# A change to a kernel

A Trainium2 kernel in Tile for eight cores. Each change is traced through the code before it is run; then its result is given, and at the end why.

## The inputs

From the reference program:

~~~python
D_MODEL = 1024
BATCH = 1
SEQ = 1024
DEPTH = 1
CHUNK = 64
N_PREV_CHUNKS = 8
BAND_CHUNKS = N_PREV_CHUNKS + 1
N_HEADS = 16
HEAD_DIM = 64
D_ATTN = N_HEADS * HEAD_DIM
D_CONV = D_MODEL
CONV_WIDTH = 3
MAX_REL = 256
D_FF = 4 * D_MODEL
N_BRANCHES = 2
EPS = 1e-6
NEG_INF = -1e30
kernel_name = "chunk_causal_hybrid_attn_shortconv_block"
_drawn_inputs = setup_float32
def setup_float32(seed: int = 0) -> dict:
    key = jax.random.key(0)
    ks = jax.random.split(key, 20)
    f32 = jnp.float32
    d_in = 3 * D_ATTN + 3 * D_CONV
    return {
        "x": jax.random.normal(ks[0], (BATCH, SEQ, D_MODEL), f32),
        "norm1_g": 1.0 + 0.05 * jax.random.normal(ks[1], (D_MODEL,), f32),
        "w_in": jax.random.normal(ks[2], (D_MODEL, d_in), f32) * D_MODEL ** -0.5,
        "q_norm_g": 1.0 + 0.05 * jax.random.normal(ks[3], (HEAD_DIM,), f32),
        "k_norm_g": 1.0 + 0.05 * jax.random.normal(ks[4], (HEAD_DIM,), f32),
        "rel_bias": 0.5 * jax.random.normal(ks[5], (N_HEADS, 2 * MAX_REL + 1), f32),
        "conv_w": jax.random.normal(ks[6], (CONV_WIDTH, D_CONV), f32) * CONV_WIDTH ** -0.5,
        "conv_b": 0.02 * jax.random.normal(ks[7], (D_CONV,), f32),
        "w_attn_proj": jax.random.normal(ks[8], (D_ATTN, D_MODEL), f32) * D_ATTN ** -0.5,
        "w_conv_proj": jax.random.normal(ks[9], (D_CONV, D_MODEL), f32) * D_CONV ** -0.5,
        "w_gate": jax.random.normal(ks[10], (D_MODEL, N_BRANCHES * D_MODEL), f32) * D_MODEL ** -0.5,
        "b_gate": 0.02 * jax.random.normal(ks[11], (N_BRANCHES * D_MODEL,), f32),
        "w_out": jax.random.normal(ks[12], (D_MODEL, D_MODEL), f32) * D_MODEL ** -0.5,
        "norm2_g": 1.0 + 0.05 * jax.random.normal(ks[13], (D_MODEL,), f32),
        "w_up": jax.random.normal(ks[14], (D_MODEL, D_FF), f32) * D_MODEL ** -0.5,
        "w_down": jax.random.normal(ks[15], (D_FF, D_MODEL), f32) * D_FF ** -0.5,
    }
def setup_float32(seed=0):
    import zlib
    import numpy as np
    out = dict(_drawn_inputs(seed))
    spreads = {}
    factors = {'q_norm_g': 8.0, 'k_norm_g': 8.0, 'conv_b': 5.523, 'b_gate': 8.0}
    for name, (base, spread) in spreads.items():
        noise = np.random.default_rng([zlib.crc32(name.encode()), seed]).standard_normal(out[name].shape)
        drawn = base * np.exp(spread * noise) if base else spread * noise
        out[name] = __import__('jax').numpy.asarray(drawn.astype(out[name].dtype))
    for name, factor in factors.items():
        out[name] = (out[name] * factor).astype(out[name].dtype)
    return out
def setup_inputs():
    return {k: jnp.asarray(v).astype(jnp.bfloat16) for k, v in setup_float32(0).items()}
~~~

## The kernel

This version passes the check below.

~~~python
import concourse.bass as bass
from concourse import mybir
from concourse.masks import make_identity
from concourse.kernels.custom_comms.mesh import (
    tile_mesh_allgather_device,
    tile_mesh_alltoall_device,
)
AF = mybir.ActivationFunctionType
ALU = mybir.AluOpType
BF = mybir.dt.bfloat16
F32 = mybir.dt.float32
GROUPS = [list(range(8))]
EPS = 1e-6
NEG = -1e30
def input_shard_spec():
    every = ("core_a", "core_b", "hbm")
    return {
        "rel_bias": (every, None),
        "conv_w": (None, every),
        "conv_b": (every,),
    }
def kernel(tc, ins, outs):
    nc = tc.nc
    x, w_in = ins["x"][0], ins["w_in"]
    out = outs[0][0]
    with (
        tc.sbuf_pool(name="const", bufs=1) as cp,
        tc.sbuf_pool(name="work", bufs=2) as wp,
        tc.sbuf_pool(name="weights", bufs=10) as wc,
        tc.psum_pool(name="ps", bufs=2) as ps,
    ):
        xts = []
        def load_x(i):
            t = wp.tile([128, 1024], BF, name=f"xt{i}", tag="xt", bufs=4)
            nc.sync.dma_start(out=t[:], in_=x[i * 128:(i + 1) * 128, :])
            xts.append(t)
        for i in range(4):
            load_x(i)
        pid = nc.sync.partition_id()
        ppid = nc.gpsimd.partition_id()
        win = cp.tile([128, 6, 8, 128], BF, name="win")
        def load_win(j):
            nc.sync.dma_start(
                out=win[:, j],
                in_=w_in[:, bass.ds(pid * 128 + j * 1024, 128)].rearrange("(k p) c -> p k c", p=128),
            )
        load_win(0)
        load_win(1)
        load_win(2)
        for i in range(4, 8):
            load_x(i)
        for j in range(3, 6):
            load_win(j)
        x_own = cp.tile([128, 1024], BF, name="x_own")
        nc.sync.dma_start(out=x_own[:], in_=x[bass.ds(pid * 128, 128), :])
        def chunk(src):
            t = wc.tile([128, 4096], BF, name="wch", tag="wch")
            p, a, b = src.shape
            v = t[:].rearrange("p (a b) -> p a b", a=a)
            nc.sync.dma_start(out=v, in_=src)
            return v
        def small(src, shape, name):
            t = cp.tile(shape, BF, name=name)
            nc.gpsimd.dma_start(out=t[:], in_=src)
            return t
        g1b = small(ins["norm1_g"][:].rearrange("(k p) -> p k", p=128), [128, 8], "g1b")
        rbs = cp.tile([2, 640], BF, name="rbs")
        nc.gpsimd.dma_start(out=rbs[:, 0:384], in_=ins["rel_bias"][:, 129:513])
        qkb = cp.tile([128, 2], BF, name="qkb")
        for h in range(2):
            nc.gpsimd.dma_start(out=qkb[h * 64:(h + 1) * 64, 0:1], in_=ins["q_norm_g"][:].unsqueeze(1))
            nc.gpsimd.dma_start(out=qkb[h * 64:(h + 1) * 64, 1:2], in_=ins["k_norm_g"][:].unsqueeze(1))
        cwb = small(ins["conv_w"][:, :].rearrange("w c -> c w"), [128, 3], "cwb")
        cbb = small(ins["conv_b"][:].unsqueeze(1), [128, 1], "cbb")
        bgb = small(ins["b_gate"][:].rearrange("(k p) -> p k", p=128), [128, 16], "bgb")
        g2b = small(ins["norm2_g"][:].rearrange("(k p) -> p k", p=128), [128, 8], "g2b")
        ident = cp.tile([128, 128], BF, name="ident")
        make_identity(nc, ident[:])
        bones = cp.tile([128, 128], BF, name="bones")
        nc.gpsimd.memset(bones[:], 0.0)
        nc.gpsimd.memset(bones[0:64, 0:64], 1.0 / 64)
        nc.gpsimd.memset(bones[64:128, 64:128], 1.0 / 64)
        eps = cp.tile([128, 1], F32, name="eps")
        nc.gpsimd.memset(eps[:], EPS)
        cw = cp.tile([128, 3], F32, name="cw")
        nc.gpsimd.tensor_copy(out=cw[:], in_=cwb[:])
        cb = cp.tile([128, 1], F32, name="cb")
        nc.gpsimd.tensor_copy(out=cb[:], in_=cbb[:])
        bg_ = cp.tile([128, 16], F32, name="bg_")
        nc.gpsimd.tensor_copy(out=bg_[:], in_=bgb[:])
        gqk = cp.tile([128, 1], F32, name="gqk")
        nc.vector.tensor_scalar(out=gqk[:], in0=qkb[:, 0:1], scalar1=qkb[:, 1:2], scalar2=0.125,
                                op0=ALU.mult, op1=ALU.mult)
        nc.gpsimd.tensor_copy(out=rbs[:, 384:512], in_=rbs[:, 383:384].to_broadcast([2, 128]))
        rbd = nc.dram_tensor("rbd", [2, 512], BF)
        nc.gpsimd.dma_start(out=rbd[:, :], in_=rbs[:, 0:512])
        brev = cp.tile([128, 2, 384], BF, name="brev")
        for h in range(2):
            nc.gpsimd.dma_start(out=brev[:, h, :], in_=bass.AP(rbd, h * 512, [[1, 128], [1, 384]]))
        bias = cp.tile([128, 2, 640], BF, name="bias")
        nc.gpsimd.tensor_copy(out=bias[:, :, 256:640], in_=brev[:, :, ::-1])
        nc.gpsimd.tensor_copy(out=bias[:, :, 0:256], in_=brev[:, :, 383:384].to_broadcast([128, 2, 256]))
        nc.gpsimd.memset(bias[0:64, :, 576:640], NEG)
        nc.gpsimd.memset(bias[64:128, :, 0:64], NEG)
        hT = cp.tile([128, 8, 1024], BF, name="hT")
        def phase_a(i):
            junk = wp.tile([128, 1024], BF, name="junk", tag="junk", bufs=1)
            ss = wp.tile([128, 2], F32, name="ss", tag="ss", bufs=4)
            nc.scalar.activation(junk[:], xts[i][:], AF.Square, accum_out=ss[:, 0:1])
            nc.scalar.activation(ss[:, 1:2], ss[:, 0:1], AF.Ln, bias=eps[:], scale=1.0 / 1024)
            rs = wp.tile([128, 1], F32, name="rs", tag="rs", bufs=4)
            nc.scalar.activation(rs[:], ss[:, 1:2], AF.Exp, scale=-0.5)
            h = wp.tile([128, 1024], BF, name="h", tag="h", bufs=2)
            nc.vector.tensor_scalar(out=h[:], in0=xts[i][:], scalar1=rs[:], scalar2=None, op0=ALU.mult)
            tp = ps.tile([128, 8, 128], BF, name="tp", tag="tp", bufs=1)
            for k in range(8):
                nc.tensor.transpose(tp[:, k, :], h[:, k * 128:(k + 1) * 128], ident[:])
            nc.vector.tensor_tensor(out=hT[:, :, i * 128:(i + 1) * 128], in0=tp[:],
                                    in1=g1b[:].unsqueeze(2).to_broadcast([128, 8, 128]), op=ALU.mult)
        QT = [cp.tile([128, 1024], BF, name=f"QT{h}") for h in range(2)]
        nc.gpsimd.memset(QT[0][64:128, :], 0.0)
        nc.gpsimd.memset(QT[1][0:64, :], 0.0)
        KT = cp.tile([128, 1024], BF, name="KT")
        V = cp.tile([128, 8, 128], BF, name="V")
        def qk(j, th):
            ts = slice(th * 512, (th + 1) * 512)
            acc = ps.tile([128, 512], F32, name="acc", tag="acc")
            for k in range(8):
                nc.tensor.matmul(acc[:], lhsT=win[:, j, k, :], rhs=hT[:, k, ts], start=(k == 0), stop=(k == 7))
            sq = wp.tile([128, 512], BF, name="sq", tag="sq")
            nc.scalar.activation(sq[:], acc[:], AF.Square)
            ms = ps.tile([128, 512], F32, name="ms", tag="o", bufs=1)
            nc.tensor.matmul(ms[:], lhsT=bones[:], rhs=sq[:], start=True, stop=True)
            rB = wp.tile([128, 512], F32, name="rB", tag="f512", bufs=4)
            nc.scalar.activation(rB[:], ms[:], AF.Ln, bias=eps[:])
            nc.scalar.activation(rB[:], rB[:], AF.Exp, scale=-0.5)
            if j == 0:
                for h in range(2):
                    hp = slice(h * 64, (h + 1) * 64)
                    nc.vector.scalar_tensor_tensor(out=QT[h][hp, ts], in0=acc[hp, :], scalar=gqk[hp, :],
                                                   in1=rB[hp, :], op0=ALU.mult, op1=ALU.mult)
            else:
                nc.vector.tensor_tensor(out=KT[:, ts], in0=acc[:], in1=rB[:], op=ALU.mult)
        def v_half(th):
            acc = ps.tile([128, 4, 128], F32, name="acc", tag="acc")
            for b in range(4):
                t0 = (th * 4 + b) * 128
                for k in range(8):
                    nc.tensor.matmul(acc[:, b, :], lhsT=hT[:, k, t0:t0 + 128], rhs=win[:, 2, k, :],
                                     start=(k == 0), stop=(k == 7))
            nc.scalar.copy(V[:, th * 4:th * 4 + 4, :], acc[:])
        U = cp.tile([128, 1026], BF, name="U")
        nc.gpsimd.memset(U[:, 0:2], 0.0)
        snd_c = cp.tile([128, 8, 128], BF, name="snd_c")
        snd_a = cp.tile([128, 8, 128], BF, name="snd_a")
        rcv_c = cp.tile([128, 8, 128], BF, name="rcv_c")
        rcv_a = cp.tile([128, 8, 128], BF, name="rcv_a")
        def proj_T(j, th):
            acc = ps.tile([128, 512], F32, name="acc", tag="acc")
            for k in range(8):
                nc.tensor.matmul(acc[:], lhsT=win[:, j, k, :], rhs=hT[:, k, th * 512:(th + 1) * 512],
                                 start=(k == 0), stop=(k == 7))
            return acc
        def conv_u(th):
            cg = proj_T(4, th)
            cgs = wp.tile([128, 512], F32, name="cgs", tag="f512", bufs=4)
            nc.scalar.copy(cgs[:], cg[:])
            xc = proj_T(5, th)
            nc.vector.tensor_tensor(out=U[:, 2 + th * 512:2 + (th + 1) * 512], in0=xc[:], in1=cgs[:], op=ALU.mult)
        def conv_y(th):
            o = th * 512
            t1 = wp.tile([128, 512], F32, name="t1", tag="f512", bufs=4)
            nc.vector.tensor_scalar(out=t1[:], in0=U[:, o + 2:o + 514], scalar1=cw[:, 2:3], scalar2=cb[:],
                                    op0=ALU.mult, op1=ALU.add)
            nc.vector.scalar_tensor_tensor(out=t1[:], in0=U[:, o + 1:o + 513], scalar=cw[:, 1:2], in1=t1[:],
                                           op0=ALU.mult, op1=ALU.add)
            nc.vector.scalar_tensor_tensor(out=t1[:], in0=U[:, o:o + 512], scalar=cw[:, 0:1], in1=t1[:],
                                           op0=ALU.mult, op1=ALU.add)
            bgp = proj_T(3, th)
            nc.vector.tensor_tensor(out=snd_c[:, th * 4:th * 4 + 4, :].rearrange("p a b -> p (a b)"),
                                    in0=bgp[:], in1=t1[:], op=ALU.mult)
        def scores(qb):
            nk = min(qb + 1, 5)
            W = nk * 128
            k0 = (qb + 1 - nk) * 128
            off = 640 - W
            Ps, rs = [], wp.tile([128, 2], F32, name="rsum", tag="rsum", bufs=3)
            for h in range(2):
                sc = ps.tile([128, 1024], F32, name="sc", tag="sc")
                for a in range(0, W, 512):
                    n = min(512, W - a)
                    nc.tensor.matmul(sc[:, a:a + n], lhsT=QT[h][:, qb * 128:(qb + 1) * 128],
                                     rhs=KT[:, k0 + a:k0 + a + n], start=True, stop=True)
                t = wp.tile([128, 640], F32, name="t", tag="t", bufs=3)
                nm = wp.tile([128, 1], F32, name="nm", tag="nm", bufs=4)
                nc.vector.tensor_tensor_reduce(out=t[:, 0:W], in0=sc[:, 0:W], in1=bias[:, h, off:off + W],
                                               scale=-1.0, scalar=3e38, op0=ALU.add, op1=ALU.min,
                                               accum_out=nm[:])
                P = wp.tile([128, 640], BF, name="P", tag="P", bufs=4)
                nc.scalar.activation(P[:, 0:W], t[:, 0:W], AF.Exp, bias=nm[:], scale=-1.0,
                                     accum_out=rs[:, h:h + 1])
                Ps.append(P)
            return qb, nk, Ps, rs
        def attend(st):
            qb, nk, Ps, rs = st
            o = ps.tile([128, 512], F32, name="o", tag="o", bufs=1)
            rr = wp.tile([128, 2], F32, name="rr", tag="rr")
            nc.vector.reciprocal(rr[:], rs[:])
            for h in range(2):
                tp = ps.tile([128, 8, 128], BF, name="tp", tag="tp", bufs=1)
                for j in range(nk):
                    nc.tensor.transpose(tp[:, j, :], Ps[h][:, j * 128:(j + 1) * 128], ident[:])
                PT = wp.tile([128, 5, 128], BF, name="PT", tag="PT")
                if h == 0:
                    nc.vector.tensor_copy(out=PT[:, 0:nk, :], in_=tp[:, 0:nk, :])
                else:
                    nc.scalar.copy(PT[:, 0:nk, :], tp[:, 0:nk, :])
                for j in range(nk):
                    nc.tensor.matmul(o[:, h * 64:(h + 1) * 64], lhsT=PT[:, j, :],
                                     rhs=V[:, qb + 1 - nk + j, h * 64:(h + 1) * 64],
                                     start=(j == 0), stop=(j == nk - 1))
            ob = wp.tile([128, 2, 64], BF, name="ob", tag="ob")
            nc.vector.tensor_tensor(out=ob[:], in0=o[:, 0:128].rearrange("p (h d) -> p h d", h=2),
                                    in1=rr[:].unsqueeze(2).to_broadcast([128, 2, 64]), op=ALU.mult)
            tp = ps.tile([128, 8, 128], BF, name="tp", tag="tp", bufs=1)
            nc.tensor.transpose(tp[:, 0, :], ob[:].rearrange("p h d -> p (h d)"), ident[:])
            nc.scalar.copy(snd_a[:, qb, :], tp[:, 0, :])
        for i in range(4):
            phase_a(i)
        qk(0, 0)
        qk(1, 0)
        v_half(0)
        for i in range(4, 8):
            phase_a(i)
        st = scores(0)
        qk(0, 1)
        qk(1, 1)
        v_half(1)
        hTo = cp.tile([128, 8, 128], BF, name="hTo")
        nc.gpsimd.tensor_copy(out=hTo[:], in_=hT[:, :, bass.ds(ppid * 128, 128)])
        wg = [chunk(ins["w_gate"][k * 256:(k + 1) * 256, :].rearrange("(k p) c -> p k c", p=128)) for k in range(4)]
        wcv = [chunk(ins["w_conv_proj"][k * 512:(k + 1) * 512, :].rearrange("(k p) c -> p k c", p=128)) for k in range(2)]
        wat = [chunk(ins["w_attn_proj"][k * 512:(k + 1) * 512, :].rearrange("(k p) c -> p k c", p=128)) for k in range(2)]
        wou = [chunk(ins["w_out"][k * 512:(k + 1) * 512, :].rearrange("(k p) c -> p k c", p=128)) for k in range(2)]
        fill = [lambda: conv_u(0), lambda: conv_u(1), lambda: conv_y(0), lambda: conv_y(1)]
        for qb in range(1, 8):
            nst = scores(qb)
            if qb % 2 == 1 and fill:
                fill.pop(0)()
            attend(st)
            st = nst
        for f in fill:
            f()
        tile_mesh_alltoall_device(tc, rcv_c[:], snd_c[:], "R p S f -> S p R f", replica_groups=GROUPS)
        attend(st)
        tile_mesh_alltoall_device(tc, rcv_a[:], snd_a[:], "R p S f -> S p R f", replica_groups=GROUPS)
        gT = cp.tile([128, 16, 128], BF, name="gT")
        for g in (1, 0):
            acc = ps.tile([128, 8, 128], F32, name="gacc", tag="sc")
            for j in range(8):
                c0 = (g * 8 + j) * 128
                for k in range(8):
                    nc.tensor.matmul(acc[:, j, :], lhsT=wg[k // 2][:, k % 2, c0:c0 + 128], rhs=hTo[:, k, :],
                                     start=(k == 0), stop=(k == 7))
                nc.scalar.activation(gT[:, g * 8 + j, :], acc[:, j, :], AF.Sigmoid, bias=bg_[:, g * 8 + j:g * 8 + j + 1])
        def proj_own(w, rcv):
            acc = ps.tile([128, 8, 128], F32, name="pacc", tag="sc")
            for j in range(8):
                for k in range(8):
                    nc.tensor.matmul(acc[:, j, :], lhsT=w[k // 4][:, k % 4, j * 128:(j + 1) * 128], rhs=rcv[:, k, :],
                                     start=(k == 0), stop=(k == 7))
            return acc
        yc = proj_own(wcv, rcv_c)
        mc = cp.tile([128, 8, 128], BF, name="mc")
        for a in range(2):
            s = slice(a * 4, a * 4 + 4)
            nc.vector.tensor_tensor(out=mc[:, s, :], in0=yc[:, s, :], in1=gT[:, 8 + a * 4:12 + a * 4, :], op=ALU.mult)
        ya = proj_own(wat, rcv_a)
        mT = cp.tile([128, 8, 128], BF, name="mT")
        for a in range(2):
            s = slice(a * 4, a * 4 + 4)
            m1 = wp.tile([128, 4, 128], BF, name="m1", tag="m1")
            nc.vector.tensor_tensor(out=m1[:], in0=ya[:, s, :], in1=gT[:, s, :], op=ALU.mult)
            nc.vector.tensor_tensor(out=mT[:, s, :], in0=m1[:], in1=mc[:, s, :], op=ALU.add)
        x2 = cp.tile([128, 1024], BF, name="x2")
        ss2 = cp.tile([128, 4], F32, name="ss2")
        xa = [ps.tile([128, 512], F32, name="xa", tag="acc") for _ in range(2)]
        for k in range(8):
            for n in range(2):
                nc.tensor.matmul(xa[n][:], lhsT=mT[:, k, :], rhs=wou[k // 4][:, k % 4, n * 512:(n + 1) * 512],
                                 start=(k == 0), stop=(k == 7))
        x2T = cp.tile([128, 8, 128], BF, name="x2T")
        tp = ps.tile([128, 8, 128], BF, name="tp", tag="tp", bufs=1)
        for n in range(2):
            cs = slice(n * 512, (n + 1) * 512)
            nc.vector.tensor_tensor(out=x2[:, cs], in0=xa[n][:], in1=x_own[:, cs], op=ALU.add)
            for k in range(n * 4, n * 4 + 4):
                nc.tensor.transpose(tp[:, k, :], x2[:, k * 128:(k + 1) * 128], ident[:])
            ks = slice(n * 4, n * 4 + 4)
            nc.vector.tensor_tensor(out=x2T[:, ks, :], in0=tp[:, ks, :],
                                    in1=g2b[:, ks].unsqueeze(2).to_broadcast([128, 4, 128]), op=ALU.mult)
        for n in range(2):
            junk = wp.tile([128, 512], BF, name="junk2", tag="junk", bufs=1)
            nc.scalar.activation(junk[:], x2[:, n * 512:(n + 1) * 512], AF.Square, accum_out=ss2[:, n:n + 1])
        r2 = cp.tile([128, 1], F32, name="r2")
        nc.vector.tensor_tensor(out=ss2[:, 2:3], in0=ss2[:, 0:1], in1=ss2[:, 1:2], op=ALU.add)
        nc.vector.tensor_scalar(out=ss2[:, 3:4], in0=ss2[:, 2:3], scalar1=1.0 / 1024, scalar2=EPS,
                                op0=ALU.mult, op1=ALU.add)
        nc.vector.reciprocal(r2[:], ss2[:, 3:4])
        uT = cp.tile([128, 32, 128], BF, name="uT")
        for c in range(8):
            wu = chunk(ins["w_up"][:, c * 512:(c + 1) * 512].rearrange("(k p) f -> p k f", p=128))
            acc = ps.tile([128, 512], F32, name="uacc", tag="acc")
            for f in range(4):
                for k in range(8):
                    nc.tensor.matmul(acc[:, f * 128:(f + 1) * 128], lhsT=wu[:, k, f * 128:(f + 1) * 128], rhs=x2T[:, k, :],
                                     start=(k == 0), stop=(k == 7))
            r = wp.tile([128, 512], F32, name="r", tag="f512", bufs=4)
            nc.scalar.activation(r[:], acc[:], AF.Relu)
            nc.vector.tensor_tensor(out=uT[:, c * 4:c * 4 + 4, :].rearrange("p a b -> p (a b)"), in0=r[:], in1=r[:],
                                    op=ALU.mult)
        for n in range(2):
            cs = slice(n * 512, (n + 1) * 512)
            acc = ps.tile([128, 512], F32, name="dacc", tag="acc")
            for c in range(4):
                wd = chunk(ins["w_down"][c * 1024:(c + 1) * 1024, cs].rearrange("(k p) f -> p k f", p=128))
                for k in range(8):
                    nc.tensor.matmul(acc[:], lhsT=uT[:, c * 8 + k, :], rhs=wd[:, k, :],
                                     start=(c == 0 and k == 0), stop=(c == 3 and k == 7))
            ob = wp.tile([128, 512], BF, name="obuf", tag="obuf")
            nc.vector.scalar_tensor_tensor(out=ob[:], in0=acc[:], scalar=r2[:], in1=x2[:, cs], op0=ALU.mult, op1=ALU.add)
            full = wc.tile([128, 8, 512], BF, name="full", tag="wch")
            tile_mesh_allgather_device(tc, full[:], ob[:], "R p f -> S p R f", replica_groups=GROUPS)
            nc.sync.dma_start(out=out[:, cs].rearrange("(r p) f -> p r f", p=128), in_=full[:])
~~~

## The check

Each version is built for the chip and then run in the instruction-level simulator with its race detector on. The run must end, and the outputs must be finite and agree with the reference within bounds. A version can fail by a data race, a semaphore race, a deadlock, NaN or inf, wrong values, a read of memory that it has not written, or a refusal by the build. The simulator fills memory that was never written with NaN and refuses most reads of bytes that still belong to an earlier tile. Tile gives a tile its slot at its first write; tiles of one tag take their slots in the order in which the code first writes them, while other ready work may be reordered; a deadlock over slots is found when the kernel is built.

## Change 1, to the kernel above

~~~diff
--- before.py
+++ after.py
@@ -26,9 +26,19 @@
     with (
         tc.sbuf_pool(name="const", bufs=1) as cp,
         tc.sbuf_pool(name="work", bufs=2) as wp,
-        tc.sbuf_pool(name="weights", bufs=10) as wc,
+        tc.sbuf_pool(name="weights", bufs=11) as wc,
         tc.psum_pool(name="ps", bufs=2) as ps,
     ):
+        def after(inst, *prev):
+            for p in prev:
+                tc.add_manual_dep(inst.ins, p.ins.name,
+                                  mybir.DependencyInfo(mybir.DependencyClass.NoSync, mybir.DependencyReason.DATA),
+                                  reason="activation table order")
+        sqrts, exps = [], []
+        eps = cp.tile([128, 1], F32, name="eps")
+        nc.vector.memset(eps[:], EPS)
+        warm = cp.tile([128, 1], F32, name="warm")
+        sqrts.append(nc.scalar.activation(warm[:], eps[:], AF.Sqrt))
         xts = []
         def load_x(i):
             t = wp.tile([128, 1024], BF, name=f"xt{i}", tag="xt", bufs=4)
@@ -44,9 +54,9 @@
                 out=win[:, j],
                 in_=w_in[:, bass.ds(pid * 128 + j * 1024, 128)].rearrange("(k p) c -> p k c", p=128),
             )
+        load_win(2)
         load_win(0)
         load_win(1)
-        load_win(2)
         for i in range(4, 8):
             load_x(i)
         for j in range(3, 6):
@@ -80,8 +90,6 @@
         nc.gpsimd.memset(bones[:], 0.0)
         nc.gpsimd.memset(bones[0:64, 0:64], 1.0 / 64)
         nc.gpsimd.memset(bones[64:128, 64:128], 1.0 / 64)
-        eps = cp.tile([128, 1], F32, name="eps")
-        nc.gpsimd.memset(eps[:], EPS)
         cw = cp.tile([128, 3], F32, name="cw")
         nc.gpsimd.tensor_copy(out=cw[:], in_=cwb[:])
         cb = cp.tile([128, 1], F32, name="cb")
@@ -104,17 +112,21 @@
         nc.gpsimd.memset(bias[64:128, :, 0:64], NEG)
         hT = cp.tile([128, 8, 1024], BF, name="hT")
         def phase_a(i):
-            junk = wp.tile([128, 1024], BF, name="junk", tag="junk", bufs=1)
+            junk = wp.tile([128, 1024], BF, name="junk", tag="junk", bufs=2)
             ss = wp.tile([128, 2], F32, name="ss", tag="ss", bufs=4)
-            nc.scalar.activation(junk[:], xts[i][:], AF.Square, accum_out=ss[:, 0:1])
-            nc.scalar.activation(ss[:, 1:2], ss[:, 0:1], AF.Ln, bias=eps[:], scale=1.0 / 1024)
+            if i in (2, 5):
+                nc.vector.tensor_tensor_reduce(out=junk[:], in0=xts[i][:], in1=xts[i][:], scale=1.0, scalar=0.0,
+                                               op0=ALU.mult, op1=ALU.add, accum_out=ss[:, 0:1])
+            else:
+                nc.scalar.activation(junk[:], xts[i][:], AF.Square, accum_out=ss[:, 0:1])
+            sqrts.append(nc.scalar.activation(ss[:, 1:2], ss[:, 0:1], AF.Sqrt, bias=eps[:], scale=1.0 / 1024))
             rs = wp.tile([128, 1], F32, name="rs", tag="rs", bufs=4)
-            nc.scalar.activation(rs[:], ss[:, 1:2], AF.Exp, scale=-0.5)
-            h = wp.tile([128, 1024], BF, name="h", tag="h", bufs=2)
-            nc.vector.tensor_scalar(out=h[:], in0=xts[i][:], scalar1=rs[:], scalar2=None, op0=ALU.mult)
-            tp = ps.tile([128, 8, 128], BF, name="tp", tag="tp", bufs=1)
+            nc.vector.reciprocal(rs[:], ss[:, 1:2])
+            dg = wp.tile([128, 128], BF, name="dg", tag="dg", bufs=2)
+            nc.vector.tensor_scalar(out=dg[:], in0=ident[:], scalar1=rs[:], scalar2=None, op0=ALU.mult)
+            tp = ps.tile([128, 8, 128], F32, name="htp", tag="sc")
             for k in range(8):
-                nc.tensor.transpose(tp[:, k, :], h[:, k * 128:(k + 1) * 128], ident[:])
+                nc.tensor.matmul(tp[:, k, :], lhsT=xts[i][:, k * 128:(k + 1) * 128], rhs=dg[:], start=True, stop=True)
             nc.vector.tensor_tensor(out=hT[:, :, i * 128:(i + 1) * 128], in0=tp[:],
                                     in1=g1b[:].unsqueeze(2).to_broadcast([128, 8, 128]), op=ALU.mult)
         QT = [cp.tile([128, 1024], BF, name=f"QT{h}") for h in range(2)]
@@ -132,8 +144,8 @@
             ms = ps.tile([128, 512], F32, name="ms", tag="o", bufs=1)
             nc.tensor.matmul(ms[:], lhsT=bones[:], rhs=sq[:], start=True, stop=True)
             rB = wp.tile([128, 512], F32, name="rB", tag="f512", bufs=4)
-            nc.scalar.activation(rB[:], ms[:], AF.Ln, bias=eps[:])
-            nc.scalar.activation(rB[:], rB[:], AF.Exp, scale=-0.5)
+            sqrts.append(nc.scalar.activation(rB[:], ms[:], AF.Sqrt, bias=eps[:]))
+            nc.vector.reciprocal(rB[:], rB[:])
             if j == 0:
                 for h in range(2):
                     hp = slice(h * 64, (h + 1) * 64)
@@ -197,8 +209,9 @@
                                                scale=-1.0, scalar=3e38, op0=ALU.add, op1=ALU.min,
                                                accum_out=nm[:])
                 P = wp.tile([128, 640], BF, name="P", tag="P", bufs=4)
-                nc.scalar.activation(P[:, 0:W], t[:, 0:W], AF.Exp, bias=nm[:], scale=-1.0,
-                                     accum_out=rs[:, h:h + 1])
+                exps.append(nc.scalar.activation(P[:, 0:W], t[:, 0:W], AF.Exp, bias=nm[:], scale=-1.0,
+                                                 accum_out=rs[:, h:h + 1]))
+                after(exps[-1], *sqrts)
                 Ps.append(P)
             return qb, nk, Ps, rs
         def attend(st):
@@ -227,15 +240,15 @@
             nc.scalar.copy(snd_a[:, qb, :], tp[:, 0, :])
         for i in range(4):
             phase_a(i)
+        v_half(0)
         qk(0, 0)
         qk(1, 0)
-        v_half(0)
         for i in range(4, 8):
             phase_a(i)
-        st = scores(0)
+        v_half(1)
         qk(0, 1)
         qk(1, 1)
-        v_half(1)
+        st = scores(0)
         hTo = cp.tile([128, 8, 128], BF, name="hTo")
         nc.gpsimd.tensor_copy(out=hTo[:], in_=hT[:, :, bass.ds(ppid * 128, 128)])
         wg = [chunk(ins["w_gate"][k * 256:(k + 1) * 256, :].rearrange("(k p) c -> p k c", p=128)) for k in range(4)]
@@ -262,7 +275,8 @@
                 for k in range(8):
                     nc.tensor.matmul(acc[:, j, :], lhsT=wg[k // 2][:, k % 2, c0:c0 + 128], rhs=hTo[:, k, :],
                                      start=(k == 0), stop=(k == 7))
-                nc.scalar.activation(gT[:, g * 8 + j, :], acc[:, j, :], AF.Sigmoid, bias=bg_[:, g * 8 + j:g * 8 + j + 1])
+                sg = nc.scalar.activation(gT[:, g * 8 + j, :], acc[:, j, :], AF.Sigmoid, bias=bg_[:, g * 8 + j:g * 8 + j + 1])
+                after(sg, *exps)
         def proj_own(w, rcv):
             acc = ps.tile([128, 8, 128], F32, name="pacc", tag="sc")
             for j in range(8):
~~~

### Trace

1. The hunks, in order.
- Pools: `weights` goes from `bufs=10` to `bufs=11`. The helper `after` adds NoSync edges. `eps` moves to the top and is set by VectorE. `warm` is new, with a Sqrt.
- `load_win(2)` is issued ahead of 0 and 1. The old gpsimd `eps` block goes.
- `phase_a`: `junk` gets `bufs=2`; i = 2 and 5 square on VectorE; Ln/Exp become Sqrt plus reciprocal; `h` goes and `dg` [128,128] arrives; the eight transposes become matmuls into `htp`, F32 [128,8,128], tag `sc`.
- `qk`: Ln/Exp become Sqrt plus `nc.vector.reciprocal(rB[:], rB[:])`.
- `scores`: each Exp is recorded and placed after all of `sqrts`.
- Order: `v_half` precedes `qk`, and `scores(0)` moves behind `qk(1, 1)`.
- Gates: each Sigmoid is placed after all of `exps`.

2. Does SBUF still hold it? One weight slot is 4096 × 2 = 8192 B, so a full sum is due, with small tiles padded to 32 B.
- const, large: win 12288, x_own 2048, rbs 1280, ident and bones 512, brev 1536, bias 2560, hT 16384, QT 4096, KT 2048, V 2048, U 2080, four exchange tiles 8192, hTo 2048, gT 4096, mc, mT, x2 and x2T 8192, uT 8192: 77600.
- const, small: g1b, qkb, cwb, cbb, bgb, g2b, eps, cw, cb, gqk, ss2, r2, warm at 32 and bg_ at 64: 480. const is 78080.
- work: xt 8192, junk 4096, ss and rs 256, dg 512, sq 2048, f512 8192, rsum 96, t 7680, nm 128, P 5120, rr 64, PT 2560, ob 512, m1 2048, obuf 2048: 43552.
- weights: 11 × 8192 = 90112.

The total is 211744 B. The Trainium skill's SBUF page gives about 208 KiB usable, about 212,800 B. About 1,100 B remain. Whether the collective helpers take SBUF of their own is not printed; the printed tiles fit.

3. PSUM: is there a ninth bank? `acc` is 2 slots of one bank, `o` 1, `tp` 1 (8 × 128 × 2 = 2048 B), `sc` 2 slots of two banks. That is 8. `htp` is 8 × 128 × 4 = 4096 B, exactly one `sc` slot, so the total does not move.

4. `eps` and `warm`. `nc.vector.memset(eps[:], EPS)` stands before the first Sqrt that uses `eps`, as input for `warm` and as bias afterwards. The cross-engine wait follows from the tracked write. Nothing reads `warm`, so its value, about 1e-3, cannot matter.

5. Load order. `win` is one tile with disjoint `win[:, j]` writes. `load_x(4)` takes the slot of xt0, whose last reader is now PE rather than VectorE. Can the sync queue block itself? Phase 0 needs xt0, `ident`, `rs`, an `sc` slot and `g1b`. `g1b` comes over the gpsimd queue and `ident` is built off the sync queue too. Nothing phase 0 needs lies behind `load_x(4)` on sync. `win` blocks 2, 0 and 1 are ahead of it, and blocks 3 to 5 are first needed by the conv fills. No cycle forms.

6. `phase_a` arithmetic. For i = 0, Square on ScalarE fills `ss[:, 0:1]`; Sqrt gives sqrt(sum/1024 + eps); the reciprocal gives the inverse RMS. `dg` = `ident` times `rs` per partition, where the partition is the token. The matmul computes lhsT.T @ rhs with `xts[i][:, k*128:(k+1)*128]` as [token, feature] and `dg` as [token, token]; the result at [feature, token] is x times that token's `rs`. That is the transposed `h`. For i = 7 it lands in `hT[:, :, 896:1024]`. The scale is rounded to bf16 in `dg` where formerly the product `h` was rounded. The size is alike, about 2^-9, and in q and k the later normalisation cancels a per-token factor except through EPS.

7. Eight `start=True` matmuls per slot, four per bank: does a later start damage an earlier one? Per the Trainium skill's PSUM page, `first_mm` clears bits and leaves the data, and each group is a single matmul with disjoint columns. All 1024 columns are written before the VectorE read. Each write is 512 B inside one bank (k = 3 ends at 2048 B).

8. For i = 2 and 5, `tensor_tensor_reduce` with mult, add, scale 1.0 and start 0.0 gives the sum of squares. Inputs are one SBUF tile, so both start in the same quadrant; `accum_out` is F32 and only the discarded `junk` is bf16. Operand legality closes on the same form in `scores`, with an F32 accumulator.

9. `junk` has `bufs=2` in `phase_a`, while the later `junk2` of the same tag says `bufs=1`. How the builder settles two counts is not printed. With either count every written byte is scratch that nobody reads, so only a refusal over the mismatch could hurt; no line shows one.

10. `qk`: Sqrt writes `rB`, VectorE inverts it in place, then the products read it on VectorE. Same-engine read after write needs a wait on this chip, and Tile tracks the tile accesses. The value is 1/sqrt(ms + eps), the same function as exp(-0.5 ln). `rB` is fully written, 512 columns, by Sqrt. Tag `f512` has 4 slots and four `rB` uses precede `cgs`.

11. The manual edges: can they form a cycle? When `scores(0)` is traced, `sqrts` holds 1 + 8 + 4 = 13 entries, all earlier in code; no Sqrt is added later. None of those depends on an Exp: they need xt, `sc`, `acc`, `o` and `f512` slots, all first written before `scores(0)`. Sigmoids come after 16 Exps, 8 calls of two heads, all traced before the gate loop. Both ends of every edge are on ScalarE and share no tile, so NoSync is enough for order. The from/to use, later instruction with an earlier name, agrees with every data edge provided that the first argument is the dependent one.

12. Slots under the new order. `sc` is first written by 8 `htp`, then 16 score tiles, then gate tiles, two slots in rotation. Each `htp` is freed by its `hT` write; score tile 0 waits for htp 6's evacuation. `P` has 4 slots: `scores(1)` fills the third and fourth, `attend` of block 0 frees the first two, then `scores(2)`. No Exp waits for a later instruction.

13. Moved reads. `v_half(0)` reads tokens 0 to 511 after phases 0 to 3, and `v_half(1)` tokens 512 to 1023 after phases 4 to 7. `scores(0)` reads QT and KT columns 0 to 127, written by `qk(0, 0)` and `qk(1, 0)`. Every read has an earlier writer.

14. Weighing. No fault follows from the printed lines. The riskiest new access is the PE read of `xts[i]` with its slot reused by `load_x(i + 4)`, closed by the slot release that includes every accessor. The remaining doubts are the space margin of about 1,100 B and the two `bufs` values of `junk`, both build matters. The forecast is a pass.

Verdict before the run: it passes the check (chance of passing: 83 in 100).

### Result

The version was refused by the build.

~~~text
AssertionError: In a pool, same tags must have the same bufs, align_bytes and offset, but bufs 1 != 2 or align_bytes 32 != 32 or offset None != None for junk
~~~

## Trying a fix

Step 9 of the trace already saw this: `phase_a` asks for tag `junk` with `bufs=2`, while `junk2` near the end asks for the same tag with `bufs=1`. The message names `junk` and bufs 1 != 2; its align_bytes and offset pairs are equal. Both sites must state one count, and 2 keeps the change.

~~~diff
--- before.py
+++ after.py
@@ -315,5 +315,5 @@
                                     in1=g2b[:, ks].unsqueeze(2).to_broadcast([128, 4, 128]), op=ALU.mult)
         for n in range(2):
-            junk = wp.tile([128, 512], BF, name="junk2", tag="junk", bufs=1)
+            junk = wp.tile([128, 512], BF, name="junk2", tag="junk", bufs=2)
             nc.scalar.activation(junk[:], x2[:, n * 512:(n + 1) * 512], AF.Square, accum_out=ss2[:, n:n + 1])
         r2 = cp.tile([128, 1], F32, name="r2")
~~~

With 2 at both sites the tag is consistent. The space sum already counted two slots of 2048 B, so 211744 B stands against about 212,800 B. The other repeated tags, `xt`, `f512`, `o`, `tp`, `sc`, `acc` and `wch`, agree in their counts. What remains is what the refusal hid: the narrow space margin, should the exchange helpers take SBUF, and the edge order between Sqrt, Exp and Sigmoid. Both look sound, so a pass is likelier. Chance of passing: 82 in 100.

The patched version passed the check.

The pass confirms that one count at both `junk` sites is accepted, and that the space margin and the Sqrt, Exp and Sigmoid edges hold in the check; the patched version was not run on a chip. The patch cures the fault for the check and gives up nothing of the change. Whether the exchange helpers take SBUF of their own stays open. No other printed tag needs mending.

## Why change 1 failed

The case is decided by the builder's rule, which the message states: within one pool, every request for a tag must give the same `bufs`, `align_bytes` and `offset`. Shapes may differ, because a tag's slots are sized to its largest tile. Before the change both requests for this tag, from the `work` pool, said `bufs=1`, which is what protected them.

On a chip. The build refuses this version, so no program exists and nothing reaches a chip.

The trace in hindsight. Step 9 reached the exact place and let it go. It noted that the later `junk2` of the same tag says `bufs=1`, called the builder's treatment of two counts not printed, and closed with "no line shows one". It named a refusal as the only thing that could hurt, yet did not let that doubt decide. Tiles of one tag share `bufs` slots, so one tag cannot have both one slot and two. The kernel before the change also gives every repeated tag a single count, for instance `bufs=4` on each `f512` tile and `bufs=1` on each `tp`. Step 14 then listed the mismatch only as a remaining doubt and forecast a pass.

The count in step 2 took two slots for `junk`, 4096 B, which fits the patched version; its total of 211744 B recounts correctly. The verdict of the remaining steps agrees with the pass of the patched version.

To carry over. When a change alters `bufs` on a pooled tile, find every other `tile()` call in that pool with the same tag and check that it asks for the same count; the builder refuses two counts for one tag, and likewise two values of `align_bytes` or of `offset`.
